# A change to a kernel

A Trainium2 kernel in raw Bass for eight cores. Each change is traced through the code before it is run; then its result is given, and at the end why.

## The inputs

From the reference program:

~~~python
D_MODEL = 1024
BATCH = 8
SEQ = 2048
DEPTH = 4
HEAD_DIM = 64
CONV_WIDTH = 3 * D_MODEL // 8
POOL_WIDTH = D_MODEL // 4
SGU_WIDTH = D_MODEL - CONV_WIDTH - POOL_WIDTH
CONV_HEADS = CONV_WIDTH // HEAD_DIM
SGU_HEADS = SGU_WIDTH // HEAD_DIM
POOL_WINDOWS = (2, 4, 8, 16)
POOL_GROUPS = len(POOL_WINDOWS)
POOL_GROUP_DIM = POOL_WIDTH // POOL_GROUPS
CONV_K = 3
CHUNK = 128
MIX_WIDTH = CONV_WIDTH + POOL_WIDTH + SGU_WIDTH
IN_WIDTH = 3 * CONV_WIDTH + POOL_WIDTH + 2 * SGU_WIDTH
D_FF = -(-8 * D_MODEL // (3 * 256)) * 256
ALPHA = float((2 * DEPTH) ** 0.25)
BETA = float((8 * DEPTH) ** -0.25)
LN_EPS = 1e-5
kernel_name = "hybrid_conv_pool_sgu_deepnorm"
def setup_inputs(seed: int = 0) -> dict:
    key = jax.random.key(seed)
    ks = jax.random.split(key, 16)
    f32 = jnp.float32
    nrm = lambda k, shape: jax.random.normal(k, shape, dtype=f32)
    x = nrm(ks[0], (BATCH, SEQ, D_MODEL))
    w_in = nrm(ks[1], (DEPTH, D_MODEL, IN_WIDTH)) * D_MODEL ** -0.5
    w_conv = nrm(ks[2], (DEPTH, CONV_K, CONV_WIDTH)) * CONV_K ** -0.5
    w_pool = nrm(ks[3], (DEPTH, POOL_GROUPS, POOL_GROUP_DIM, POOL_GROUP_DIM)) * POOL_GROUP_DIM ** -0.5
    pool_scale = 1.0 + 0.1 * nrm(ks[4], (DEPTH, POOL_WIDTH))
    sgu_ln_g = 1.0 + 0.1 * nrm(ks[5], (DEPTH, SGU_WIDTH))
    w_spatial = nrm(ks[6], (DEPTH, SGU_HEADS, CHUNK, CHUNK)) * CHUNK ** -0.5
    b_spatial = 1.0 + 0.1 * nrm(ks[7], (DEPTH, SGU_HEADS, CHUNK))
    w_o = nrm(ks[8], (DEPTH, MIX_WIDTH, D_MODEL)) * (MIX_WIDTH ** -0.5) * BETA
    ln1_g = 1.0 + 0.1 * nrm(ks[9], (DEPTH, D_MODEL))
    ln1_b = 0.02 * nrm(ks[10], (DEPTH, D_MODEL))
    w_gate_up = nrm(ks[11], (DEPTH, D_MODEL, 2 * D_FF)) * D_MODEL ** -0.5
    w_down = nrm(ks[12], (DEPTH, D_FF, D_MODEL)) * (D_FF ** -0.5) * BETA
    ln2_g = 1.0 + 0.1 * nrm(ks[13], (DEPTH, D_MODEL))
    ln2_b = 0.02 * nrm(ks[14], (DEPTH, D_MODEL))
    return {"x": x, "w_in": w_in, "w_conv": w_conv, "w_pool": w_pool,
            "pool_scale": pool_scale, "sgu_ln_g": sgu_ln_g, "w_spatial": w_spatial,
            "b_spatial": b_spatial, "w_o": w_o, "ln1_g": ln1_g, "ln1_b": ln1_b,
            "w_gate_up": w_gate_up, "w_down": w_down, "ln2_g": ln2_g, "ln2_b": ln2_b}
~~~

## The kernel

This version passes the check below. Parts that the changes do not touch are left out, as marked.

~~~python
import numpy as np
import concourse.bass as bass
import concourse.mybir as mybir
from concourse.bass_utils import run_bass_kernel_spmd
from contextlib import ExitStack
F32 = mybir.dt.float32
BF16 = mybir.dt.bfloat16
AF = mybir.ActivationFunctionType
ALU = mybir.AluOpType
AX = mybir.AxisListType.X
DEPTH = 4
D = 1024
SEQ = 2048
NT = 16
NG = 4
C0 = 384
PW = 256
SW = 384
DFF = 2816
NFF = DFF // 128
ALPHA = float((2 * DEPTH) ** 0.25)
EPS = 1e-5
POOL_WINDOWS = (2, 4, 8, 16)
SLABS = ((0, 12), (12, 10))
SLOTS = 8
LOADS = 77
CHUNKS = (("p", 0), ("p", 1), ("xa", 0), ("gc", 0), ("gb", 0), ("xa", 1), ("gc", 1), ("gb", 1),
          ("xa", 2), ("gc", 2), ("gb", 2), ("u", 0), ("u", 1), ("u", 2))
CHUNK_AT = {c: (q // 2, q % 2) for q, c in enumerate(CHUNKS)}
CHUNK_COL = {"xa": 0, "gb": C0, "gc": 2 * C0, "p": 3 * C0, "u": 3 * C0 + PW}
V_COL = 3 * C0 + PW + SW
# ... lines 32 to 45 left out
def vtile(l, i):
    return 16 * l + i
def pair(l, n, c):
    return 2 * (4 * l + n) + c
def triple(l, n, j):
    return 3 * (4 * l + n) + j
def unit(l, n, u):
    return 5 * (4 * l + n) + u
def otile(l, i, nh):
    return 96 * l + 2 * i + nh
def dtile(l, h, s, i, nh):
    return 96 * l + 32 + 16 * (2 * h + s) + 2 * i + nh
def norm(l, w, i):
    return 32 * l + 16 * w + i
def group(l, h, m):
    return 22 * (2 * l + h) + m
def gload(h, m):
    return 11 + 33 * h + m + (6 if m >= 12 else 0)
def dload(h, s, q):
    return 11 + 33 * h + (12, 28)[s] + q
def build_program():
    nc = bass.Bass("TRN2", target_bir_lowering=False, dynamic_dma_scratch_size=4096)
    dr = lambda name, shape, dt=F32, kind="ExternalInput": nc.dram_tensor(name, shape, dt, kind=kind)
# ... lines 69 to 87 left out
    with ExitStack() as es:
        sb = lambda n, s, d=F32: es.enter_context(nc.sbuf_tensor(n, s, d))
        sem = lambda n: es.enter_context(nc.semaphore(n))
        X = sb("X", [128, NT, D])
        XT = sb("XT", [128, 8, SEQ], BF16)
        BIG = sb("BIG", [128, 8 * SEQ], BF16)
        W = [sb(f"W{r}", [128, 2048], BF16) for r in range(SLOTS)]
        VW = sb("VW", [128, 3, 1536], BF16)
        GBUF = sb("GBUF", [128, D])
        BBUF = sb("BBUF", [128, D])
        ident_b = sb("ident_b", [128, 128], BF16)
        maskT = sb("maskT", [128, 128])
        WMT = sb("WMT", [128, 6, 128], BF16)
        BT = sb("BT", [128, 3, 128])
        GSG = [sb(f"GSG{p}", [128, 3]) for p in range(2)]
        WC = [sb(f"WC{p}", [128, 3, 3]) for p in range(2)]
        PSC = [sb(f"PSC{p}", [128, 2]) for p in range(2)]
        WPBD = [sb(f"WPBD{p}", [128, 2, 128], BF16) for p in range(2)]
        PINV = sb("PINV", [128, 2, 16])
        PINVW = sb("PINVW", [128, 2])
        FLAG = sb("FLAG", [128, 1])
        CNH = sb("CNH", [128, 8])
        CEPS = sb("CEPS", [128, 8])
        HALO = sb("HALO", [128, 5, 16])
        VN = [sb(f"VN{p}", [128, SW], BF16) for p in range(5)]
        XB = [sb(f"XB{p}", [128, D], BF16) for p in range(2)]
        SQ = sb("SQ", [128, D], BF16)
        VR = sb("VR", [128, 4 * SW])
        TR = sb("TR", [128, 6 * 528])
        ER = sb("ER", [128, 3 * 512])
        SM = [sb(f"SM{p}", [128, 8, 6]) for p in range(6)]
        MV = sb("MV", [128, 32, 6])
        PS = [es.enter_context(nc.psum_tensor(f"P{b}", [128, 512], F32)) for b in range(8)]
        VB = [VR[:, SW * p:SW * (p + 1)] for p in range(4)]
        TB = [TR[:, 528 * p:528 * (p + 1)] for p in range(6)]
        EB = [ER[:, 512 * p:512 * (p + 1)] for p in range(3)]
        MIX = BIG[:].rearrange("p (k t) -> p k t", t=SEQ)
        ACT_ = BIG[:, 0:12 * 1024].rearrange("p (k t) -> p k t", t=1024)
        SPARE = [BIG[:, 12 * 1024 + 1024 * q:12 * 1024 + 1024 * (q + 1)].bitcast(F32) for q in range(4)]
        FU = [VR[:, 0:512], VR[:, 512:1024]]
        FV = [VR[:, 1024:1536], EB[0]]
        FW = [EB[1], EB[2]]
        FG = [SPARE[0], SPARE[1]]
        BX = TR[:, 0:3072].bitcast(BF16).rearrange("p (j k t) -> p j k t", j=3, t=512)
# ... lines 132 to 148 left out
        def slot(l, pos):
            return (LOADS * l + pos) % SLOTS
        def loaded(l, pos):
            return 16 * ((LOADS * l + pos) // SLOTS + 1)
        def used_up(k):
# ... lines 154 to 164 left out
            if p < 18:
                return m_out, dtile(l, h, 0, 7, 1) + 1
            if p < 28:
                return m_fu2, group(l, h, p - 6) + 1
            return m_out, dtile(l, h, 1, 7, 1) + 1
        def tset(l, n, u):
            s = 3 * (unit(l, n, u) % 2)
            return TB[s], TB[s + 1], TB[s + 2]
        def set_free(l, n, u):
            k = unit(l, n, u) - 2
            if k < 0:
                return None
            g, q = divmod(k, 5)
            return (m_po, 2 * g + q + 1) if q < 2 else (v_conv, 3 * g + q - 2 + 1)
        v3 = lambda h: h.rearrange("p (h d) -> p h d", d=64)
        def tensor_program(e):
            freed = []
            def bank(key, done, value):
                k = len(freed)
                if k >= 8:
                    e.wait_ge(*freed[k - 8])
                freed.append((done, value))
                where[key] = k % 8
                return PS[k % 8]
            def transposes(q):
                e.wait_ge(v_cast0, q + 1)
                o = bank(("t", q), a_xt, q + 1)[:].bitcast(BF16).rearrange("p (k t) -> p k t", t=128)
                for k in range(8):
                    r = e.transpose(o[:, k, :], XB[q % 2][:, k * 128:(k + 1) * 128], ident_b[:])
                r.then_inc(m_tr, 1)
            def value_tile(l, i):
# ... lines 196 to 198 left out
                if l == 0:
                    e.wait_ge(a_xt, i + 1)
                else:
                    e.wait_ge(d_xt[i % 2], 16 * (norm(l - 1, 1, i) // 2 + 1))
                o = bank(("v", vtile(l, i)), v_sum, 2 * vtile(l, i) + 2)
                for k in range(8):
# ... lines 205 to 207 left out
            def chunk(l, n, c, j, signal, done, value):
                pos, half = CHUNK_AT[(c, j)]
                if n == 0 and half == 0:
                    e.wait_ge(d_w[slot(l, pos)], loaded(l, pos))
                o = bank((c, l, n, j), done, value)
                w = W[slot(l, pos)][:].rearrange("p (h kc n) -> p h kc n", h=2, n=128)
                for k in range(8):
                    r = e.matmul(o[:], lhsT=w[:, half, k, :], rhs=XT[:, k, n * 512:(n + 1) * 512], start=(k == 0), stop=(k == 7))
                r.then_inc(signal, 1)
            def pool_out(l, n, c):
                if n == 0 and c == 0:
                    e.wait_ge(d_wp, 64 * (l + 1))
                e.wait_ge(v_pd, pair(l, n, c) + 1)
                z, ta, tb = tset(l, n, c)
                o = bank(("po", l, n, c), a_po, pair(l, n, c) + 1)
                e.matmul(o[:], lhsT=WPBD[l % 2][:, c, :], rhs=ta.bitcast(BF16)[:, 0:512], start=True, stop=True).then_inc(m_po, 1)
            def spatial(l, n, j):
                if j == 0:
                    e.wait_ge(v_vn, vtile(l, 4 * n + 3) + 1)
                    if n == 0:
                        e.wait_ge(v_wmt, 2 * (l + 1))
                o = bank(("sg", l, n, j), v_sg, triple(l, n, j) + 1)
                for t in range(4):
                    vn = VN[vtile(l, 4 * n + t) % 5]
                    for h in range(2):
                        r = e.matmul(o[64 * h:64 * h + 64, t * 128:(t + 1) * 128], lhsT=vn[:, (2 * j + h) * 64:(2 * j + h + 1) * 64], rhs=WMT[:, 2 * j + h, :],
                                     start=True, stop=True)
                r.then_inc(m_sg, 1)
            def out_tile(l, i, nh):
                if i == 0 and nh == 0:
                    for q in range(4):
                        e.wait_ge(d_w[slot(l, 7 + q)], loaded(l, 7 + q))
                if nh == 0 and i % 4 == 0:
                    n = i // 4
                    e.wait_ge(v_conv, triple(l, n, 2) + 1)
                    e.wait_ge(a_po, pair(l, n, 1) + 1)
                    e.wait_ge(v_sg, triple(l, n, 2) + 1)
                k0 = otile(l, i, nh)
                o = bank(("o", k0), v_res, k0 + 1)
                for k in range(8):
                    w = W[slot(l, 7 + k // 2)][:].rearrange("p (kc n) -> p kc n", n=D)
                    r = e.matmul(o[:], lhsT=MIX[:, k, i * 128:(i + 1) * 128], rhs=w[:, k % 2, nh * 512:(nh + 1) * 512], start=(k == 0), stop=(k == 7))
                r.then_inc(m_out, 1)
            def gate_up(l, h, m):
# ... lines 252 to 258 left out
                def product(o, lhs, rhs, first, signal):
                    for k in range(4):
                        r = e.matmul(o[:], lhsT=lhs[:, k, :], rhs=rhs(k), start=(first and k == 0), stop=(k == 3), skip_group_check=not first)
                    r.then_inc(signal, 1)
                ou = bank(("fu", g), v_t22, g + 1)
# ... lines 264 to 276 left out
            def down(l, h, s):
                m0, nk = SLABS[s]
                for q in range(nk // 2):
                    e.wait_ge(d_w[slot(l, dload(h, s, q))], loaded(l, dload(h, s, q)))
                ws = [W[slot(l, dload(h, s, q))][:].rearrange("p (kc n) -> p kc n", n=D) for q in range(nk // 2)]
                def products(o, i, nh, ks):
                    for k in ks:
                        r = e.matmul(o[:], lhsT=ACT_[:, k, i * 128:(i + 1) * 128], rhs=ws[k // 2][:, k % 2, nh * 512:(nh + 1) * 512], start=(k == 0), stop=(k == nk - 1))
                    return r
                e.wait_ge(g_o2, group(l, h, m0 + nk - 2) + 1)
                first = [bank(("o", dtile(l, h, s, 0, nh)), v_res, dtile(l, h, s, 0, nh) + 1) for nh in range(2)]
                for nh in range(2):
                    products(first[nh], 0, nh, range(nk - 1))
                e.wait_ge(g_o1, group(l, h, m0 + nk - 1) + 1)
                e.wait_ge(g_o2, group(l, h, m0 + nk - 1) + 1)
                for nh in range(2):
                    products(first[nh], 0, nh, (nk - 1,)).then_inc(m_out, 1)
                for i in range(1, 8):
                    for nh in range(2):
                        o = bank(("o", dtile(l, h, s, i, nh)), v_res, dtile(l, h, s, i, nh) + 1)
                        products(o, i, nh, range(nk)).then_inc(m_out, 1)
            e.wait_ge(v_id, 1)
            for q in range(4):
                transposes(q)
            for l in range(DEPTH):
                for n in range(NG):
                    first = l == 0 and n < NG - 1
                    for t in range(4):
                        value_tile(l, 4 * n + t)
                    if l > 0:
                        e.wait_ge(d_xt[0], 16 * (norm(l - 1, 1, 4 * n + 2) // 2 + 1))
                    chunk(l, n, "p", 0, m_p, a_p, pair(l, n, 0) + 1)
                    chunk(l, n, "p", 1, m_p, a_p, pair(l, n, 1) + 1)
# ... lines 310 to 325 left out
                for h in range(2):
                    for s, (m0, nm) in enumerate(SLABS):
                        for m in range(m0, m0 + nm):
                            gate_up(l, h, m)
                        down(l, h, s)
        def scalar_program(e):
            def evict(q):
                e.wait_ge(m_tr, q + 1)
                p = PS[where[("t", q)]][:].bitcast(BF16).rearrange("p (k t) -> p k t", t=128)
                e.activation(out=XT[:, :, q * 128:(q + 1) * 128], in_=p, func=AF.Copy).then_inc(a_xt, 1)
            def value_gelu(l, i):
                k = vtile(l, i)
                e.wait_ge(m_v, k + 1)
                if k >= 4:
                    e.wait_ge(v_vn, k - 4 + 1)
                p = PS[where[("v", k)]]
                e.activation(out=VB[k % 4], in_=p[:, 0:SW], func=AF.Gelu).then_inc(a_vg, 1)
                e.wait_ge(a_vg, k + 1)
                e.activation(out=p[:, 0:SW], in_=VB[k % 4], func=AF.Square).then_inc(a_vq, 1)
            def pool_in(l, n, c):
                e.wait_ge(m_p, pair(l, n, c) + 1)
                e.wait_ge(g_halo, unit(l, n, c) + 1)
                z, ta, tb = tset(l, n, c)
                e.activation(out=z[:, 16:528], in_=PS[where[("p", l, n, c)]][:], func=AF.Copy).then_inc(a_p, 1)
            def pool_out(l, n, c):
                e.wait_ge(m_po, pair(l, n, c) + 1)
                e.activation(out=MIX[:, 3 + c, n * 512:(n + 1) * 512], in_=PS[where[("po", l, n, c)]][:], func=AF.Identity,
                             scale=PSC[l % 2][:, c:c + 1]).then_inc(a_po, 1)
            def conv_xa(l, n, j):
                e.wait_ge(m_xa, triple(l, n, j) + 1)
                e.wait_ge(g_halo, unit(l, n, 2 + j) + 1)
                z, ta, tb = tset(l, n, 2 + j)
                e.activation(out=ta[:, 0:512], in_=PS[where[("xa", l, n, j)]][:], func=AF.Copy).then_inc(a_xa, 1)
            def conv_tap(l, n, j):
                e.wait_ge(v_z, triple(l, n, j) + 1)
                z, ta, tb = tset(l, n, 2 + j)
                e.activation(out=tb[:, 0:512], in_=z[:, 16:528], func=AF.Copy, scale=WC[l % 2][:, j, 2:3]).then_inc(a_tb, 1)
            def gate_gelu(l, n, j):
                k = triple(l, n, j)
                e.wait_ge(m_u, k + 1)
                if k >= 3:
                    e.wait_ge(v_sg, k - 3 + 1)
                e.activation(out=EB[j], in_=PS[where[("u", l, n, j)]][:], func=AF.Gelu).then_inc(a_u, 1)
            def squares(l, w, i):
                k = norm(l, w, i)
                e.wait_ge(v_nm, k + 1)
                e.activation(out=SQ[:], in_=X[:, i, :], func=AF.Square, bias=MV[:, k % 32, 2:3], accum_out=MV[:, k % 32, 3:4]).then_inc(a_sq, 1)
            def cast(l, w, i):
                k = norm(l, w, i)
                if l == DEPTH - 1 and w == 1:
                    return
                e.wait_ge(v_beta, k + 1)
                if k >= 2:
                    e.wait_ge(d_xt[k % 2], 16 * (k // 2))
                else:
                    e.wait_ge(m_tr, 16)
                e.activation(out=XB[k % 2][:], in_=X[:, i, :], func=AF.Copy).then_inc(a_cast, 1)
            def copy_u(g):
                e.wait_ge(m_fu, g + 1)
                if g >= 2:
                    e.wait_ge(g_o1, g - 2 + 1)
                e.activation(out=FU[g % 2], in_=PS[where[("fu", g)]][:], func=AF.Copy).then_inc(a_fu, 1)
            def copy_v(g):
                e.wait_ge(m_fv, g + 1)
                if g >= 2:
                    e.wait_ge(g_o2, g - 2 + 1)
                e.activation(out=FV[g % 2], in_=PS[where[("fv", g)]][:], func=AF.Copy).then_inc(a_fv, 1)
            def copy_w(g):
                e.wait_ge(m_fv2, g + 1)
                e.activation(out=FW[g % 2], in_=PS[where[("fv", g)]][:], func=AF.Copy).then_inc(a_fw, 1)
            def silu_1(g):
                e.wait_ge(v_c11, g + 1)
                e.activation(out=FG[g % 2], in_=PS[where[("fx", g)]][:], func=AF.Silu).then_inc(a_g1, 1)
            def silu_2(g):
                e.wait_ge(g_c22, g + 1)
                e.activation(out=FV[g % 2], in_=FV[g % 2], func=AF.Silu).then_inc(a_g2, 1)
            for q in range(4):
                evict(q)
            for l in range(DEPTH):
                e.wait_ge(d_par, 144 * (l + 1))
                for n in range(NG):
                    first = l == 0 and n < NG - 1
                    for t in range(4):
                        if n == 0 and l > 0 and t < 3:
                            cast(l - 1, 1, 13 + t)
                        value_gelu(l, 4 * n + t)
                    pool_in(l, n, 0)
                    pool_in(l, n, 1)
                    if first:
                        evict(4 * n + 4)
                    for j in range(3):
                        conv_xa(l, n, j)
                        conv_tap(l, n, j)
                        if j < 2:
                            pool_out(l, n, j)
                        if first:
                            evict(4 * n + 5 + j)
                    for j in range(3):
                        gate_gelu(l, n, j)
                for i in range(NT):
                    squares(l, 0, i)
                    if 3 <= i < 11:
                        cast(l, 0, i - 3)
                for h in range(2):
                    for s, (m0, nm) in enumerate(SLABS):
                        for m in range(m0, m0 + nm):
                            g = group(l, h, m)
                            copy_u(g)
                            copy_v(g)
                            if m > m0:
                                silu_2(g - 1)
                            if m % 2 == 0 and 2 <= m < 18:
                                cast(l, h, (0 if h else 8) + (m - 2) // 2)
                            copy_w(g)
                            silu_1(g)
                        silu_2(g)
                        if s == 1:
                            for i in range(8):
                                squares(l, 1, 8 * h + i)
                                if h == 1 and i >= 3:
                                    cast(l, 1, 8 * h + i - 3)
        def vector_program(e):
            chain = [0]
            def value_stats(l, i):
                k = vtile(l, i)
                r = lambda q: SM[k % 6][:, q, :]
                e.wait_ge(a_vq, k + 1)
                e.tensor_reduce(out=r(0), in_=v3(VB[k % 4]), axis=AX, op=ALU.add).then_inc(v_sum, 1)
                e.tensor_reduce(out=r(1), in_=v3(PS[where[("v", k)]][:, 0:SW]), axis=AX, op=ALU.add).then_inc(v_sum, 1)
                e.wait_ge(v_sum, 2 * k + 1)
                e.tensor_scalar(out=r(2), in0=r(0), scalar1=1.0 / 64, scalar2=None, op0=ALU.mult).then_inc(v_mean, 1)
                e.wait_ge(v_mean, k + 1)
                e.tensor_tensor(out=r(3), in0=r(2), in1=r(2), op=ALU.mult).then_inc(v_m2, 1)
                e.wait_ge(v_m2, k + 1)
                e.wait_ge(v_sum, 2 * k + 2)
                e.scalar_tensor_tensor(out=r(4), in0=r(1), scalar=1.0 / 64, in1=r(3), op0=ALU.mult, op1=ALU.subtract).then_inc(v_var, 1)
            def value_norm(l, i):
                k = vtile(l, i)
                e.wait_ge(g_vsub, k + 1)
                e.wait_ge(g_vpow, k + 1)
                if k >= 5:
                    e.wait_ge(m_sg, 3 * ((k - 5) // 4) + 3)
                e.tensor_tensor(out=v3(VN[k % 5][:]), in0=v3(VB[k % 4]), in1=SM[k % 6][:, 6, :].unsqueeze(2).to_broadcast([128, 6, 64]), op=ALU.mult).then_inc(v_vn, 1)
            def follow(inst):
                chain[0] += 1
                inst.then_inc(v_pch, 1)
            def pooling(l, n, c):
                z, ta, tb = tset(l, n, c)
                e.wait_ge(g_padd, pair(l, n, c) + 1)
                sh, st = (2, 3) if c == 0 else (8, 15)
                if c == 1:
                    follow(e.tensor_tensor(out=tb[:, 3:528], in0=ta[:, 3:528], in1=ta[:, 1:526], op=ALU.add))
                    e.wait_ge(v_pch, chain[0])
                    follow(e.tensor_tensor(out=ta[:, 7:528], in0=tb[:, 7:528], in1=tb[:, 3:524], op=ALU.add))
                    e.wait_ge(v_pch, chain[0])
                follow(e.scalar_tensor_tensor(out=tb[:, st:528], in0=ta[:, st - sh:528 - sh], scalar=FLAG[:, 0:1], in1=ta[:, st:528], op0=ALU.mult, op1=ALU.add))
                e.wait_ge(v_pch, chain[0])
                db = ta.bitcast(BF16)
                d = e.scalar_tensor_tensor(out=db[:, 0:512], in0=tb[:, 16:528], scalar=PINVW[:, c:c + 1], in1=z[:, 16:528], op0=ALU.mult, op1=ALU.subtract)
                if n == 0:
                    follow(e.tensor_tensor(out=ta[:, 512:528], in0=tb[:, 16:32], in1=PINV[:, c, :], op=ALU.mult))
                    e.wait_ge(v_pch, chain[0])
                    d = e.tensor_tensor(out=db[:, 0:16], in0=ta[:, 512:528], in1=z[:, 16:32], op=ALU.subtract)
                d.then_inc(v_pd, 1)
            def conv_z(l, n, j):
                k = triple(l, n, j)
                z, ta, tb = tset(l, n, 2 + j)
                e.wait_ge(m_gc, k + 1)
                e.wait_ge(a_xa, k + 1)
                e.tensor_tensor(out=z[:, 16:528], in0=PS[where[("gc", l, n, j)]][:], in1=ta[:, 0:512], op=ALU.mult).then_inc(v_z, 1)
            def conv_taps(l, n, j):
                k = triple(l, n, j)
                z, ta, tb = tset(l, n, 2 + j)
                e.wait_ge(a_tb, k + 1)
                e.scalar_tensor_tensor(out=tb[:, 0:512], in0=z[:, 15:527], scalar=WC[l % 2][:, j, 1:2], in1=tb[:, 0:512], op0=ALU.mult, op1=ALU.add).then_inc(v_y, 1)
                e.wait_ge(v_y, 2 * k + 1)
                e.scalar_tensor_tensor(out=tb[:, 0:512], in0=z[:, 14:526], scalar=WC[l % 2][:, j, 0:1], in1=tb[:, 0:512], op0=ALU.mult, op1=ALU.add).then_inc(v_y, 1)
            def conv_out(l, n, j):
                k = triple(l, n, j)
                z, ta, tb = tset(l, n, 2 + j)
                e.wait_ge(m_gb, k + 1)
                e.wait_ge(v_y, 2 * k + 2)
                e.tensor_tensor(out=MIX[:, j, n * 512:(n + 1) * 512], in0=PS[where[("gb", l, n, j)]][:], in1=tb[:, 0:512], op=ALU.mult).then_inc(v_conv, 1)
            def spatial_bias(l, n, j):
                k = triple(l, n, j)
                m = PS[where[("sg", l, n, j)]][:].rearrange("p (a t) -> p a t", t=128)
                e.wait_ge(m_sg, k + 1)
                e.scalar_tensor_tensor(out=m, in0=m, scalar=GSG[l % 2][:, j:j + 1], in1=BT[:, j, :].unsqueeze(1).to_broadcast([128, 4, 128]),
                                       op0=ALU.mult, op1=ALU.add).then_inc(v_sga, 1)
            def spatial_gate(l, n, j):
                k = triple(l, n, j)
                e.wait_ge(v_sga, k + 1)
                e.wait_ge(a_u, k + 1)
                e.tensor_tensor(out=MIX[:, 5 + j, n * 512:(n + 1) * 512], in0=PS[where[("sg", l, n, j)]][:], in1=EB[j], op=ALU.mult).then_inc(v_sg, 1)
            def spatial_weights(l):
                e.wait_ge(d_wsp, 32 * (l + 1))
                if l > 0:
                    e.wait_ge(m_sg, triple(l - 1, 3, 2) + 1)
                for k in range(2):
                    e.tensor_tensor(out=WMT[:, 3 * k:3 * k + 3, :], in0=SPARE[2 + k][:, 0:384].rearrange("p (h t) -> p h t", t=128),
                                    in1=maskT[:].unsqueeze(1).to_broadcast([128, 3, 128]), op=ALU.mult).then_inc(v_wmt, 1)
            def residual(k, i, nh, alpha, kn):
                xs = X[:, i, nh * 512:(nh + 1) * 512]
                e.wait_ge(m_out, k + 1)
                e.scalar_tensor_tensor(out=xs, in0=xs, scalar=alpha, in1=PS[where[("o", k)]][:], op0=ALU.mult, op1=ALU.add,
                                       accum_out=None if kn is None else MV[:, kn % 32, nh:nh + 1]).then_inc(v_res, 1)
            def mean(l, w, i):
                k = norm(l, w, i)
                last = otile(l, i, 1) if w == 0 else dtile(l, i // 8, 1, i % 8, 1)
                e.wait_ge(v_res, last + 1)
                mv = MV[:, k % 32, :]
                e.tensor_scalar(out=mv[:, 2:3], in0=mv[:, 0:1], scalar1=mv[:, 1:2], scalar2=-1.0 / D, op0=ALU.add, op1=ALU.mult).then_inc(v_nm, 1)
            def variance(l, w, i):
                k = norm(l, w, i)
                mv = MV[:, k % 32, :]
                e.wait_ge(a_sq, k + 1)
                e.tensor_scalar(out=mv[:, 4:5], in0=mv[:, 3:4], scalar1=1.0 / D, scalar2=EPS, op0=ALU.mult, op1=ALU.add).then_inc(v_ve, 1)
            def gamma(l, w, i):
                k = norm(l, w, i)
                if i == 0:
                    e.wait_ge(d_gb, 32 * (2 * l + w + 1))
                e.wait_ge(a_sq, k + 1)
                e.scalar_tensor_tensor(out=X[:, i, :], in0=X[:, i, :], scalar=MV[:, k % 32, 2:3], in1=GBUF[:], op0=ALU.add, op1=ALU.mult).then_inc(v_gam, 1)
            def beta(l, w, i):
                k = norm(l, w, i)
                e.wait_ge(v_gam, k + 1)
                e.wait_ge(g_lpow, k + 1)
                e.scalar_tensor_tensor(out=X[:, i, :], in0=X[:, i, :], scalar=MV[:, k % 32, 5:6], in1=BBUF[:], op0=ALU.mult, op1=ALU.add).then_inc(v_beta, 1)
            def token_sums(l, h, c):
                at = 1024 * h + 256 * c
                for i in (8 * h + 2 * c, 8 * h + 2 * c + 1, 8 * h + 4 + 2 * c, 8 * h + 5 + 2 * c):
                    k = norm(l, 0, i)
                    e.wait_ge(d_xt[k % 2], 16 * (k // 2 + 1))
                if l + h > 0:
                    e.wait_ge(m_fu2, group(l, h, 0))
                cols = slice(256 * c, 256 * c + 256)
                n1 = XT[:, :, at:at + 256].rearrange("p (b k) t -> p b k t", b=2)
                n2 = XT[:, :, at + 512:at + 768].rearrange("p (b k) t -> p b k t", b=2)
                e.scalar_tensor_tensor(out=BX[:, 0, :, cols], in0=n1[:, 0], scalar=-1.0, in1=n2[:, 1], op0=ALU.mult, op1=ALU.subtract).then_inc(v_bread, 1)
                e.tensor_tensor(out=BX[:, 1:3, :, cols], in0=n1, in1=n2, op=ALU.add).then_inc(v_bread, 1)
                e.wait_ge(v_bread, 2 * (2 * (2 * l + h) + c) + 2)
                b12_b21 = [[8 * SEQ, 128], [4 * SEQ - 512, 2], [SEQ, 4], [1, 256]]
                b22_b11 = [[8 * SEQ, 128], [-4 * SEQ - 512, 2], [SEQ, 4], [1, 256]]
                e.tensor_tensor(out=bass.AP(XT, at + 512, b12_b21), in0=bass.AP(XT, at + 512, b12_b21), in1=bass.AP(XT, 4 * SEQ + at + 512, b22_b11),
                                op=ALU.subtract).then_inc(v_bsum, 1)
            def weight_sums_1(l, h, m):
                g = group(l, h, m)
                pos = gload(h, m)
                w = W[slot(l, pos)]
                e.wait_ge(d_w[slot(l, pos)], loaded(l, pos))
                if g >= 3:
                    e.wait_ge(m_fu2, g - 3 + 1)
                b = w[:].rearrange("p (b n) -> p b n", n=512)
                s = VW[:, g % 3, :].rearrange("p (b n) -> p b n", n=512)
                e.tensor_tensor(out=s[:, 0:2, :], in0=bass.AP(w, 0, [[2048, 128], [1024, 2], [1, 512]]), in1=b[:, 3, :].unsqueeze(1).to_broadcast([128, 2, 512]), op=ALU.add).then_inc(v_wread, 1)
                e.tensor_tensor(out=s[:, 2, :], in0=b[:, 0, :], in1=b[:, 1, :], op=ALU.add).then_inc(v_wread, 1)
            def weight_sums_2(l, h, m):
                e.wait_ge(v_wread, 2 * group(l, h, m) + 2)
                w = W[slot(l, gload(h, m))]
                e.tensor_tensor(out=bass.AP(w, 512, [[2048, 128], [512, 2], [1, 512]]), in0=bass.AP(w, 512, [[2048, 128], [-512, 2], [1, 512]]),
                                in1=bass.AP(w, 1536, [[2048, 128], [-512, 2], [1, 512]]), op=ALU.subtract).then_inc(v_wsum, 1)
            def sum_21(g):
                e.wait_ge(m_fx, g + 1)
                e.wait_ge(a_fu, g + 1)
                e.tensor_tensor(out=FU[g % 2], in0=PS[where[("fx", g)]][:], in1=FU[g % 2], op=ALU.add).then_inc(v_c21, 1)
            def sum_12(g):
                e.wait_ge(m_fy, g + 1)
                e.wait_ge(a_fv, g + 1)
                e.tensor_tensor(out=FV[g % 2], in0=PS[where[("fy", g)]][:], in1=FV[g % 2], op=ALU.add).then_inc(v_c12, 1)
            def sum_11(g):
                e.wait_ge(m_fx2, g + 1)
                e.wait_ge(a_fw, g + 1)
                e.tensor_tensor(out=PS[where[("fx", g)]][:], in0=PS[where[("fx", g)]][:], in1=FW[g % 2], op=ALU.subtract).then_inc(v_c11, 1)
            def part_22(g):
                e.wait_ge(m_fu2, g + 1)
                e.wait_ge(v_c11, g + 1)
                e.tensor_tensor(out=FW[g % 2], in0=FW[g % 2], in1=PS[where[("fu", g)]][:], op=ALU.add).then_inc(v_t22, 1)
            def cast_in(i):
                e.wait_ge(d_x[i], 16)
                if i >= 2:
                    e.wait_ge(m_tr, i - 2 + 1)
                e.tensor_copy(out=XB[i % 2][:], in_=X[:, i, :]).then_inc(v_cast0, 1)
            def late_norm(l, h, m):
                if m < 16:
                    (beta if m % 2 else gamma)(l, h, (0 if h else 8) + m // 2)
            e.wait_ge(d_id, 16)
            e.tensor_copy(out=ident_b[:], in_=VB[0][:, 0:128]).then_inc(v_id, 1)
            for i in range(4):
                cast_in(i)
            e.wait_ge(d_const, 64)
            spatial_weights(0)
            for l in range(DEPTH):
                e.wait_ge(d_par, 144 * (l + 1))
                for n in range(NG):
                    first = l == 0 and n < NG - 1
                    for t in range(4):
                        if n == 0 and l > 0 and t < 2:
                            if t == 0:
                                variance(l - 1, 1, 15)
                                gamma(l - 1, 1, 15)
                            beta(l - 1, 1, 14 + t)
                        value_stats(l, 4 * n + t)
                        if t >= 2:
                            value_norm(l, 4 * n + t - 2)
                    if first:
                        cast_in(4 * n + 4)
                    pooling(l, n, 0)
                    value_norm(l, 4 * n + 2)
                    value_norm(l, 4 * n + 3)
                    conv_z(l, n, 0)
                    if first:
                        cast_in(4 * n + 5)
                    pooling(l, n, 1)
                    conv_taps(l, n, 0)
                    conv_z(l, n, 1)
                    conv_out(l, n, 0)
                    if first:
                        cast_in(4 * n + 6)
                    conv_taps(l, n, 1)
                    conv_z(l, n, 2)
                    conv_out(l, n, 1)
                    if first:
                        cast_in(4 * n + 7)
                    conv_taps(l, n, 2)
                    spatial_bias(l, n, 0)
                    conv_out(l, n, 2)
                    spatial_gate(l, n, 0)
                    spatial_bias(l, n, 1)
                    spatial_bias(l, n, 2)
                    spatial_gate(l, n, 1)
                    spatial_gate(l, n, 2)
                for i in range(NT + 1):
                    if i < NT:
                        residual(otile(l, i, 0), i, 0, ALPHA, norm(l, 0, i))
                        residual(otile(l, i, 1), i, 1, ALPHA, norm(l, 0, i))
                    if i >= 1:
                        variance(l, 0, i - 1)
                    if i < NT:
                        mean(l, 0, i)
                    if 1 <= i < 9:
                        gamma(l, 0, i - 1)
                    if 2 <= i < 10:
                        beta(l, 0, i - 2)
                    if i in (11, 12):
                        weight_sums_1(l, 0, i - 11)
                        weight_sums_2(l, 0, i - 11)
                    if i in (13, 14):
                        token_sums(l, 0, i - 13)
                for h in range(2):
                    for s, (m0, nm) in enumerate(SLABS):
                        for m in range(m0, m0 + nm):
                            g = group(l, h, m)
                            if m + 2 < m0 + nm:
                                weight_sums_1(l, h, m + 2)
                            sum_21(g)
                            sum_12(g)
                            if m + 2 < m0 + nm:
                                weight_sums_2(l, h, m + 2)
                            late_norm(l, h, m)
                            sum_11(g)
                            part_22(g)
                        if h == 0 and s == 0 and l + 1 < DEPTH:
                            spatial_weights(l + 1)
                        for i in range(8):
                            t = 8 * h + i
                            for nh in range(2):
                                residual(dtile(l, h, s, i, nh), t, nh, ALPHA if s == 0 else 1.0, norm(l, 1, t) if s == 1 else None)
                            if s == 1:
                                if i >= 1:
                                    variance(l, 1, t - 1)
                                mean(l, 1, t)
                                if h == 0 and i in (3, 4):
                                    token_sums(l, 1, i - 3)
                                if h == 1 and i >= 1:
                                    gamma(l, 1, t - 1)
                                if h == 1 and i >= 2:
                                    beta(l, 1, t - 2)
                            if i in (5, 6):
                                if s == 0:
                                    weight_sums_1(l, h, 12 + i - 5)
                                    weight_sums_2(l, h, 12 + i - 5)
                                elif h == 0:
                                    weight_sums_1(l, 1, i - 5)
                                    weight_sums_2(l, 1, i - 5)
                        if s == 1 and h == 0:
                            variance(l, 1, 7)
            variance(DEPTH - 1, 1, 15)
            gamma(DEPTH - 1, 1, 15)
            beta(DEPTH - 1, 1, 14)
            beta(DEPTH - 1, 1, 15)
        def gpsimd_program(e):
            issued = [0]
            def loads_to(k):
                while issued[0] < min(k, LOADS * DEPTH):
                    k0 = issued[0]
                    l, pos = divmod(k0, LOADS)
                    if pos < 7:
                        src = w_c_d[l, pos]
                    elif pos < 11:
                        src = w_o_d[l, pos - 7]
                    else:
                        p = (pos - 11) % 33
                        src = w_gu_d[l, p] if p < 12 else w_dn_d[l, p - 12] if p < 18 else w_gu_d[l, p - 6] if p < 28 else w_dn_d[l, p - 22]
                    if k0 >= SLOTS:
                        e.wait_ge(*used_up(k0 - SLOTS))
                    e.dma_start(out=W[k0 % SLOTS][:], in_=src).then_inc(d_w[k0 % SLOTS], 16)
                    issued[0] += 1
            def value_weights(l):
                if l > 0:
                    e.wait_ge(m_fu2, group(l - 1, 1, 21) + 1)
                for q in range(2):
                    e.dma_start(out=VW[:, q, :], in_=w_v_d[l, q]).then_inc(d_v[q], 16)
            def pool_weights(l):
                for c in range(2):
                    for h in range(2):
                        e.dma_start(out=WPBD[l % 2][h * 64:(h + 1) * 64, c, h * 64:(h + 1) * 64], in_=w_pool_d[l, 2 * c + h]).then_inc(d_wp, 16)
            def value_sub(l, i):
                k = vtile(l, i)
                e.wait_ge(v_mean, k + 1)
                e.tensor_tensor(out=v3(VB[k % 4]), in0=v3(VB[k % 4]), in1=SM[k % 6][:, 2, :].unsqueeze(2).to_broadcast([128, 6, 64]),
                                op=ALU.subtract).then_inc(g_vsub, 1)
            def value_rstd(l, i):
                k = vtile(l, i)
                r = lambda q: SM[k % 6][:, q, :]
                e.wait_ge(v_var, k + 1)
                e.tensor_tensor(out=r(5), in0=r(4), in1=CEPS[:, 0:6], op=ALU.add).then_inc(g_veps, 1)
                e.wait_ge(g_veps, k + 1)
                e.tensor_tensor(out=r(6), in0=r(5), in1=CNH[:, 0:6], op=ALU.pow).then_inc(g_vpow, 1)
            def halo(l, n, u):
                z, ta, tb = tset(l, n, u)
                free = set_free(l, n, u)
                if free is not None:
                    e.wait_ge(*free)
                if n == 0 and u == 0 and l > 0:
                    e.wait_ge(m_fu2, group(l - 1, 1, 21) + 1)
                if n == 0:
                    e.memset(z[:, 0:16], 0.0).then_inc(g_halo, 1)
                else:
                    e.wait_ge(g_keep, (3 * l + n - 1) * 5 + u + 1)
                    e.tensor_copy(out=z[:, 0:16], in_=HALO[:, u, :]).then_inc(g_halo, 1)
            def keep(l, n, u):
                if n < NG - 1:
                    z, ta, tb = tset(l, n, u)
                    if u < 2:
                        e.wait_ge(a_p, pair(l, n, u) + 1)
                    else:
                        e.wait_ge(v_z, triple(l, n, u - 2) + 1)
                    e.tensor_copy(out=HALO[:, u, :], in_=z[:, 512:528]).then_inc(g_keep, 1)
            def pool_add(l, n, c):
                z, ta, tb = tset(l, n, c)
                e.wait_ge(a_p, pair(l, n, c) + 1)
                e.wait_ge(g_halo, unit(l, n, c) + 1)
                e.tensor_tensor(out=ta[:, 1:528], in0=z[:, 1:528], in1=z[:, 0:527], op=ALU.add).then_inc(g_padd, 1)
            def rstd(l, w, i):
                k = norm(l, w, i)
                e.wait_ge(v_ve, k + 1)
                e.tensor_tensor(out=MV[:, k % 32, 5:6], in0=MV[:, k % 32, 4:5], in1=CNH[:, 0:1], op=ALU.pow).then_inc(g_lpow, 1)
            def gated(l, h, m):
                g = group(l, h, m)
                ml = m - 12 if m >= 12 else m
                e.wait_ge(v_t22, g + 1)
                e.wait_ge(v_c12, g + 1)
                e.tensor_tensor(out=FW[g % 2], in0=FV[g % 2], in1=FW[g % 2], op=ALU.subtract).then_inc(g_c22, 1)
                e.wait_ge(a_g1, g + 1)
                e.wait_ge(v_c21, g + 1)
                e.tensor_tensor(out=ACT_[:, ml, 0:512], in0=FG[g % 2], in1=FU[g % 2], op=ALU.mult).then_inc(g_o1, 1)
                e.wait_ge(a_g2, g + 1)
                e.wait_ge(g_c22, g + 1)
                e.tensor_tensor(out=ACT_[:, ml, 512:1024], in0=FV[g % 2], in1=FW[g % 2], op=ALU.mult).then_inc(g_o2, 1)
# ... lines 795 to 802 left out
            for l in range(DEPTH):
                base = LOADS * l
                for n in range(NG):
                    for t in range(4):
                        if n == 0 and l > 0 and t == 0:
                            rstd(l - 1, 1, 15)
                        value_sub(l, 4 * n + t)
# ... lines 810 to 834 left out
                for h in range(2):
                    f0 = base + 11 + 33 * h
                    for s, (m0, nm) in enumerate(SLABS):
                        loads_to(f0 + (8, 26)[s])
                        for m in range(m0, m0 + nm):
                            gated(l, h, m)
                            loads_to(f0 + m + (9 if s == 0 else 15))
                        if s == 0:
                            loads_to(f0 + 20)
                        else:
                            loads_to(f0 + 36)
                            if h == 1 and l + 1 < DEPTH:
                                value_weights(l + 1)
                            for i in range(8 if h == 0 else 7):
                                rstd(l, 1, 8 * h + i)
            rstd(DEPTH - 1, 1, 15)
        def sync_program(e):
            def norm_params(l, w):
                for buf, name in ((GBUF, f"ln{w + 1}_g"), (BBUF, f"ln{w + 1}_b")):
                    e.dma_start(out=buf[:], in_=bass.AP(ln_h[name], l * D, [[0, 128], [1, D]])).then_inc(d_gb, 16)
            def mixer_params(l):
                p = l % 2
                for k in range(2):
                    e.dma_start(out=SPARE[2 + k][:, 0:384].rearrange("p (h t) -> p h t", t=128), in_=w_spT_d[l][:, 3 * k:3 * k + 3, :]).then_inc(d_wsp, 16)
                for j in range(3):
                    for h in range(2):
                        e.dma_start(out=BT[64 * h:64 * h + 64, j, :], in_=bass.AP(b_sp_h, l * 768 + (2 * j + h) * 128, [[0, 64], [1, 128]])).then_inc(d_par, 16)
                e.dma_start(out=GSG[p][:], in_=sgu_gT_d[l]).then_inc(d_par, 16)
                e.dma_start(out=WC[p][:], in_=w_convT_d[l]).then_inc(d_par, 16)
                e.dma_start(out=PSC[p][:], in_=pscale_d[l]).then_inc(d_par, 16)
            def transpose(l, w, i):
                k = norm(l, w, i)
                e.wait_ge(a_cast, k + 1)
                if w == 1:
                    e.wait_ge(m_fu2, group(l, i // 8, 21) + 1)
                else:
                    e.wait_ge(m_u, triple(l, 3, 2) + 1)
                e.dma_start_transpose(out=XT[:, :, i * 128:(i + 1) * 128], in_=XB[k % 2][:]).then_inc(d_xt[k % 2], 16)
            e.dma_start(out=VB[0][:, 0:128], in_=c_ident_d).then_inc(d_id, 16)
            for i in range(NT):
                e.dma_start(out=X[:, i, :], in_=x_d[i * 128:(i + 1) * 128, :]).then_inc(d_x[i], 16)
                if i == 3:
                    e.dma_start(out=maskT[:], in_=c_maskT_d).then_inc(d_const, 16)
                    e.dma_start(out=PINV[:], in_=c_pinv_d).then_inc(d_const, 16)
                    e.dma_start(out=PINVW[:], in_=c_pinvw_d).then_inc(d_const, 16)
                    e.dma_start(out=FLAG[:], in_=c_flag_d).then_inc(d_const, 16)
                    mixer_params(0)
            norm_params(0, 0)
            for l in range(DEPTH):
                for i in range(NT):
                    transpose(l, 0, i)
                    if i == 12 and l + 1 < DEPTH:
                        e.wait_ge(m_out, otile(l, 15, 1) + 1)
                        mixer_params(l + 1)
                e.wait_ge(v_beta, norm(l, 0, 15) + 1)
                norm_params(l, 1)
                if l + 1 < DEPTH:
                    for i in range(NT):
                        transpose(l, 1, i)
                    norm_params(l + 1, 0)
            for i in range(NT):
                e.wait_ge(v_beta, norm(DEPTH - 1, 1, i) + 1)
                e.dma_start(out=out_d[i * 128:(i + 1) * 128, :], in_=X[:, i, :]).then_inc(d_out, 16)
            e.wait_ge(d_out, 16 * NT)
        with nc.Block() as block:
            block.tensor(tensor_program)
            block.scalar(scalar_program)
            block.vector(vector_program)
            block.gpsimd(gpsimd_program)
            block.sync(sync_program)
    return nc
def _host_inputs(inputs, b):
    f = lambda a: np.ascontiguousarray(np.asarray(a, dtype=np.float32))
    w_in = np.asarray(inputs["w_in"])
    col = lambda c, n=128: w_in[:, :, c:c + n].reshape(DEPTH, 8, 128, n).transpose(0, 2, 1, 3)
    chunks = [col(CHUNK_COL[k] + 128 * j) for k, j in CHUNKS]
    pairs = np.stack([np.stack(chunks[q:q + 2], axis=2) for q in range(0, 14, 2)], axis=1)
    wv = col(V_COL, SW).reshape(DEPTH, 128, 2, 4 * SW).transpose(0, 2, 1, 3)
    gu = np.asarray(inputs["w_gate_up"]).reshape(DEPTH, 8, 128, 2, NFF, 128).transpose(0, 4, 2, 3, 1, 5)
    m = {
        "x": f(inputs["x"][b]),
        "w_chunks": f(pairs.reshape(DEPTH, 7, 128, 2048)),
        "w_v": f(wv),
        "w_convT": f(np.asarray(inputs["w_conv"]).reshape(DEPTH, 3, 3, 128).transpose(0, 3, 2, 1)),
        "w_pool": f(inputs["w_pool"]),
        "pool_scaleT": f(np.asarray(inputs["pool_scale"]).reshape(DEPTH, 2, 128).transpose(0, 2, 1)),
        "sgu_ln_gT": f(np.asarray(inputs["sgu_ln_g"]).reshape(DEPTH, 3, 128).transpose(0, 2, 1)),
        "w_spatialT": f(np.asarray(inputs["w_spatial"]).transpose(0, 3, 1, 2)),
        "b_spatial": f(inputs["b_spatial"]),
        "w_o_t": f(np.asarray(inputs["w_o"]).reshape(DEPTH, 4, 2, 128, D).transpose(0, 1, 3, 2, 4).reshape(DEPTH, 4, 128, 2048)),
        "ln1_g": f(inputs["ln1_g"]), "ln1_b": f(inputs["ln1_b"]),
        "ln2_g": f(inputs["ln2_g"]), "ln2_b": f(inputs["ln2_b"]),
        "w_gu_t": f(gu.reshape(DEPTH, NFF, 128, 2048)),
        "w_dn_t": f(np.asarray(inputs["w_down"]).reshape(DEPTH, NFF // 2, 2, 128, D).transpose(0, 1, 3, 2, 4).reshape(DEPTH, NFF // 2, 128, 2048)),
    }
    m.update(_const_inputs())
    return m
_NC_CACHE = {}
def kernel(**inputs):
    key = "full"
    if key not in _NC_CACHE:
        _NC_CACHE[key] = build_program()
    nc = _NC_CACHE[key]
    in_maps = [_host_inputs(inputs, b) for b in range(8)]
    res = run_bass_kernel_spmd(nc, in_maps, core_ids=list(range(8)))
    out = np.stack([np.asarray(r["out"], dtype=np.float32) for r in res.results], axis=0)
    return out
~~~

## The check

Each version is built for the chip and then run in the instruction-level simulator with its race detector on. The run must end, and the outputs must be finite and agree with the reference within bounds. A version can fail by a data race, a semaphore race, a deadlock, NaN or inf, wrong values, a read of memory that it has not written, or a refusal by the build. The simulator fills memory that was never written with NaN and refuses most reads of bytes that still belong to an earlier tile.

## Change 1, to the kernel above

~~~diff
--- before.py
+++ after.py
@@ -434,11 +434,12 @@
                             copy_v(g)
                             if m > m0:
                                 silu_2(g - 1)
-                            if m % 2 == 0 and 2 <= m < 18:
-                                cast(l, h, (0 if h else 8) + (m - 2) // 2)
                             copy_w(g)
                             silu_1(g)
                         silu_2(g)
+                        if s == 0:
+                            for i in range(8):
+                                cast(l, h, i + (0 if h else 8))
                         if s == 1:
                             for i in range(8):
                                 squares(l, 1, 8 * h + i)
@@ -605,9 +606,6 @@
                 if i >= 2:
                     e.wait_ge(m_tr, i - 2 + 1)
                 e.tensor_copy(out=XB[i % 2][:], in_=X[:, i, :]).then_inc(v_cast0, 1)
-            def late_norm(l, h, m):
-                if m < 16:
-                    (beta if m % 2 else gamma)(l, h, (0 if h else 8) + m // 2)
             e.wait_ge(d_id, 16)
             e.tensor_copy(out=ident_b[:], in_=VB[0][:, 0:128]).then_inc(v_id, 1)
             for i in range(4):
@@ -675,22 +673,25 @@
                     for s, (m0, nm) in enumerate(SLABS):
                         for m in range(m0, m0 + nm):
                             g = group(l, h, m)
-                            if m + 2 < m0 + nm:
-                                weight_sums_1(l, h, m + 2)
                             sum_21(g)
                             sum_12(g)
                             if m + 2 < m0 + nm:
+                                weight_sums_1(l, h, m + 2)
                                 weight_sums_2(l, h, m + 2)
-                            late_norm(l, h, m)
                             sum_11(g)
                             part_22(g)
                         if h == 0 and s == 0 and l + 1 < DEPTH:
                             spatial_weights(l + 1)
                         for i in range(8):
                             t = 8 * h + i
-                            for nh in range(2):
-                                residual(dtile(l, h, s, i, nh), t, nh, ALPHA if s == 0 else 1.0, norm(l, 1, t) if s == 1 else None)
-                            if s == 1:
+                            if s == 0:
+                                gamma(l, h, i + (0 if h else 8))
+                                residual(dtile(l, h, 0, i, 0), t, 0, ALPHA, None)
+                                beta(l, h, i + (0 if h else 8))
+                                residual(dtile(l, h, 0, i, 1), t, 1, ALPHA, None)
+                            else:
+                                residual(dtile(l, h, 1, i, 0), t, 0, 1.0, norm(l, 1, t))
+                                residual(dtile(l, h, 1, i, 1), t, 1, 1.0, norm(l, 1, t))
                                 if i >= 1:
                                     variance(l, 1, t - 1)
                                 mean(l, 1, t)
~~~

### Trace

1. The diff, hunk by hunk.
 - Scalar: `cast(l, h, ...)` leaves the slab's m loop. All eight casts now follow the last `silu_2(g)` of slab 0. Touched: X, XB, `v_beta`, `a_cast`, `d_xt`.
 - Vector: `late_norm` is deleted. Its gamma and beta touched X, MV, GBUF, BBUF, `v_gam` and `v_beta`.
 - Vector, m loop: `weight_sums_1` moves behind `sum_21` and `sum_12`; the `late_norm` call goes. Touched: W slots, VW, `v_wread`, `v_wsum`.
 - Vector, residual loop: in slab 0, gamma and beta now alternate with the two residuals of each trip. The slab 1 branch keeps the same calls.

2. Which norms move? The old `late_norm(l, h, m)` called gamma or beta with w = h. For h = 0 that is norm (l, 0) on tiles 8 to 15 over m = 0..15. For h = 1 it is norm (l, 1) on tiles 0 to 7. The new calls `gamma(l, h, i + (0 if h else 8))` and the matching beta cover the same tiles, in the same order, for i = 0..7. For l = 0, h = 0, beta takes `v_beta` from 8 (tiles 0 to 7, done in the mixer loop by `if 2 <= i < 10`) to 16. The set and its count agree.

3. Could gamma on tile 8 + i collide with the residual beside it? With h = 0 the residual writes `X[:, t, ...]` with t = i in 0..7, and gamma and beta write tiles 8..15. With h = 1 the residual writes 8..15 and the norms 0..7. The tiles are disjoint. Within a tile, beta follows gamma through `e.wait_ge(v_gam, k + 1)`, and gamma follows the squares through `e.wait_ge(a_sq, k + 1)`. No hazard here.

4. Do the moved weight sums still reach TensorE in time? Trip m = 0 of slab 0 now runs `sum_21(0)` and `sum_12(0)` before the sums for m = 2. Groups 0 and 1 were prepared in the mixer loop at i = 11, 12, so their products need nothing from this loop's weight sums. For m = 5, `sum_21` of group 5 needs `m_fx`; the sums for m = 5 were made at m = 3. For m = 9 the last ones are made, for m = 11. The write of `VW[:, g % 3, :]` still stands behind `e.wait_ge(m_fu2, g - 3 + 1)`, and `weight_sums_2` behind `e.wait_ge(v_wread, 2 * group(l, h, m) + 2)`. The body of `gate_up` is partly left out, so its own waits are not judged; the order of sums before their group is kept by two trips.

5. Legality of operands: gamma, beta, residual and cast keep their operand forms, engines and memories. No new name or buffer appears.

6. Who consumes the moved casts? The sync engine's loop runs `transpose(l, 0, i)` for i = 0..15, and each begins `e.wait_ge(a_cast, k + 1)`. For l = 0, casts 0 to 7 come from the mixer loop (`if 3 <= i < 11`), so `a_cast` reaches 8 and transposes 0 to 7 can be issued. Transpose 8 needs `a_cast` at 9. `cast(0, 0, 8)` begins `e.wait_ge(v_beta, k + 1)`, that is `v_beta` at 9, which now comes from the first beta of the slab 0 residual loop.

 Question: does anything on the sync queue after these transposes have to happen before that residual loop starts?

7. The sync loop contains `if i == 12 and l + 1 < DEPTH:` then `e.wait_ge(m_out, otile(l, 15, 1) + 1)` and `mixer_params(l + 1)`. This stands after `transpose(l, 0, 12)` in the sync program, so it is reached only once `a_cast` is at norm(0, 0, 12) + 1 = 13. `mixer_params(1)` issues the two loads of SPARE[2] and SPARE[3], each `.then_inc(d_wsp, 16)`. `mixer_params(0)` has left `d_wsp` at 32; the second pair takes it to 64.

8. The vector program, after slab 0's m loop with h = 0, runs
 `if h == 0 and s == 0 and l + 1 < DEPTH:` `spatial_weights(l + 1)`,
 and only then `for i in range(8):` with the new gamma and beta. `spatial_weights(1)` opens with `e.wait_ge(d_wsp, 32 * (l + 1))`, here 64.

9. In the previous order the chain closed. Beta of tile 12 ran at m = 9, and its cast on the scalar engine at m = 10, (10 − 2) // 2 + 8 = 12, both inside slab 0. Thus sync could pass transpose 12 and issue `mixer_params(1)` before or while vector waited in `spatial_weights(1)`. That dependency is what the change reorders.

10. In the new order, with values at l = 0, h = 0, end of the m loop of slab 0:
 - vector waits for `d_wsp` ≥ 64 and holds `v_beta` at 8;
 - scalar, having finished `silu_2(11)`, waits in `cast(0, 0, 8)` for `v_beta` ≥ 9;
 - sync waits in `transpose(0, 0, 8)` for `a_cast` ≥ 9, with `a_cast` at 8, so `mixer_params(1)` is not issued and `d_wsp` stays at 32.

 Each of the three waits is met only by an instruction behind one of the other two. The cycle is vector to sync to scalar to vector.

11. Could another increment break it? In the printed lines `d_wsp` is raised only in `mixer_params`, twice per layer, and its target of 32 per layer matches exactly that. `v_beta` is raised only in `beta`, and `a_cast` only in `cast`. The gpsimd program is partly left out; its printed helpers raise none of the three. Two loads of 16 per layer account for the whole target, which leaves no room for an extra source. Engines have their own instruction streams and meet only through semaphores, as the Trainium skill says on the architecture page, so nothing else lets vector step past its wait.

12. Do the engines arrive at these points, or stop earlier? Vector's m loop needs tensor, scalar and gpsimd only: `sum_11` waits for `m_fx2` and `a_fw`, `part_22` for `m_fu2` and `v_c11`. Scalar's m loop lost its casts, so it waits only on the group semaphores. Tensor needs `v_t22` to reuse banks, which vector gives. Nothing printed in slab 0's m loops waits on a transpose of tiles 8 to 15. Tensor then starts `down(0, 0, 0)` and stalls on `v_res`, since its banks are released by residuals that vector never issues. All of this is reached on every schedule.

13. Does a race come first? Up to the stall, vector runs the same arithmetic with only `weight_sums_1` shifted (step 4) and norms missing. The later casts touch nothing before their `v_beta` wait. No unordered access was found on the way.

14. Weighing: the disjoint tiles and moved weight sums hold, but the circular wait of step 10 is certain at the first layer's first slab. No data hazard precedes it. The forecast is that the run never ends: vector is held in `spatial_weights(1)`, scalar in `cast(0, 0, 8)` and sync in `transpose(0, 0, 8)`.

Verdict before the run: it deadlocks (chance of passing: 2 in 100).

### Result

The version deadlocked.

~~~text
DeadlockException: Deadlock detected!
simulate(): machine quiescent with 5 timeline(s) still parked — deadlock:
  Core 0: DVE waits for SP, SP waits for ACT, ACT waits for DVE.
  Core 0: DVE is stuck at I-18724 (EventSemaphore, just before kernel.py:526): d_wsp (Sem119) is 32 and must be >= 64. SP I-28330 (DMACopy, kernel.py:859) would add 16, but comes 16 instructions after I-28314, where SP is stuck; 5 more instructions would add to it.
  Core 0: SP is stuck at I-28314 (EventSemaphore, just before kernel.py:873): a_cast (Sem160) is 8 and must be >= 9. ACT I-14665 (Activation, kernel.py:382) would add 1, but comes 2 instructions after I-14663, where ACT is stuck; 103 more instructions would add to it.
  Core 0: ACT is stuck at I-14663 (EventSemaphore, just before kernel.py:382): v_beta (Sem186) is 8 and must be >= 9. DVE I-18734 (TensorScalarPtr, kernel.py:554) would add 1, but comes 10 instructions after I-18724, where DVE is stuck; 119 more instructions would add to it.
  Core 0: PE is stuck at I-1860 (EventSemaphore, just before kernel.py:284): v_res (Sem182) is 32 and must be >= 33. DVE I-18731 (TensorScalarPtr, kernel.py:531) would add 1, but comes 7 instructions after I-18724, where DVE is stuck; 351 more instructions would add to it.
  Core 0: PL is stuck at I-25365 (EventSemaphore, just before kernel.py:732): m_out (Sem143) is 40 and must be >= 48. PE I-1872 (Matmult, kernel.py:284) would add 1, but comes 12 instructions after I-1860, where PE is stuck; 343 more instructions would add to it.
~~~

## Trying a fix

Step 10 found it: DVE waits for `d_wsp` ≥ 64 at 32, SP for `a_cast` ≥ 9 at 8, ACT for `v_beta` ≥ 9 at 8. The call `spatial_weights(l + 1)` must stand behind the moved betas; merely reordering SP's load would not free vector in time.

~~~diff
--- before.py
+++ after.py
@@ -681,6 +681,4 @@
                             sum_11(g)
                             part_22(g)
-                        if h == 0 and s == 0 and l + 1 < DEPTH:
-                            spatial_weights(l + 1)
                         for i in range(8):
                             t = 8 * h + i
@@ -709,4 +707,6 @@
                                     weight_sums_1(l, 1, i - 5)
                                     weight_sums_2(l, 1, i - 5)
+                        if h == 0 and s == 0 and l + 1 < DEPTH:
+                            spatial_weights(l + 1)
                         if s == 1 and h == 0:
                             variance(l, 1, 7)
~~~

Vector now issues the betas of tiles 8 to 15 before it waits for `d_wsp`, so the casts, transpose 12 and `mixer_params(1)` can all proceed. SPARE[2] and SPARE[3] lie above the columns of ACT_, and WMT is next needed in the following layer. The remaining risk is a second stall or race after the first slab that the deadlock hid; the printed waits for XB, XT and the weight slots show none. Chance of passing: 90 in 100.

The patched version passed the check.

The run confirms that the moved call lets the program end with correct outputs; the patched version was not run on a chip. It cures the fault, but gives up the mask product's place before the residuals. The cause's "must stand behind" and "would not free vector in time" are false: by the printed waits, at l = 0 a `mixer_params(l + 1)` issued after transpose 7, still behind its own wait, needs `a_cast` at 8 and `m_out` at 32, and both are reached without any step of vector's slab 0.

## Why change 1 failed

The rule comes from the code and the message: a wait ends only when its increment is issued, and each program issues in order. In the passing kernel, `late_norm` in the m loop ran the beta of tile 12 at m = 9 and its cast followed at m = 10, both without needing vector to leave `spatial_weights(1)`. On a chip the waits would hang too: the Trainium skill's page on debugging hangs lists unsatisfiable semaphore waits as a cause (not run).

The trace in hindsight. The forecast reached the real cause. Step 10 decided it, with all three waits as the message gives them. The numbers that hold on a recount are the beta of tile 12 at m = 9 (8 + 9 // 2), its cast at m = 10, the `a_cast` target of 13, and the `v_res` stall of step 12, where dtile(0, 0, 0, 0, 0) + 1 is 33.

Step 4 left `gate_up` unjudged, and step 11 argued past the hidden part of the gpsimd program from the 32-per-layer count. The result settles the second doubt: nothing raised `d_wsp` past 32. The pass of the patched version bears out step 3 and the order of sums in step 4. PL's stall, which the trace did not predict, follows from PE: `m_out` 40 against 48.

To carry over. When work moves past a blocking wait on one queue, follow what the moved increments release through the other queues, in their issue order, and check whether that wait's own increment lies behind them.
